# A change to a kernel

A Trainium2 kernel in Tile. Each change is traced through the code before it is run; then its result is given, and at the end why.

## The inputs

From the reference program:

~~~python
D_MODEL = 1024
BATCH = 1
SEQ = 2048
DEPTH = 1
MEM_TOKENS = 256
ROPE_THETA = 10000.0
RMS_EPS = 1e-6
Q_BLOCK = 128
NEG_INF = -1e30
MLA_HEADS = 8
Q_LORA = 256
KV_LORA = 128
MLA_NOPE = 64
MLA_ROPE = 32
MLA_QK = MLA_NOPE + MLA_ROPE
MLA_V = 64
MLA_W = MLA_HEADS * MLA_V
DIFF_HEADS = 4
DIFF_D = 32
DIFF_V = 2 * DIFF_D
DIFF_W = DIFF_HEADS * DIFF_V
MEM_HEADS = 4
MEM_D = 64
MEM_W = MEM_HEADS * MEM_D
D_MIX = MLA_W + DIFF_W + MEM_W
IN_SPLITS = [
    Q_LORA,
    KV_LORA,
    MLA_ROPE,
    DIFF_HEADS * 2 * DIFF_D,
    DIFF_HEADS * 2 * DIFF_D,
    DIFF_W,
    MEM_W,
    D_MIX,
]
D_IN = int(sum(IN_SPLITS))
IN_OFFSETS = [int(v) for v in np.cumsum(IN_SPLITS)[:-1]]
kernel_name = "hymba_mla_diffattn_memory_block"
_drawn_inputs = setup_inputs
def setup_inputs(seed: int = 0) -> dict:
    key = jax.random.key(seed)
    ks = jax.random.split(key, 24)
    f32 = jnp.float32
    def nrm(k, shape, fan_in):
        return jax.random.normal(k, shape, f32) * (fan_in ** -0.5)
    def gain(k, shape):
        return 1.0 + 0.01 * jax.random.normal(k, shape, f32)
    x = jax.random.normal(ks[0], (BATCH, SEQ, D_MODEL), f32)
    mem = jax.random.normal(ks[1], (BATCH, MEM_TOKENS, D_MODEL), f32)
    offsets = jax.random.randint(ks[2], (BATCH, 1), 0, 4096, dtype=jnp.int32)
    positions = offsets + jnp.arange(SEQ, dtype=jnp.int32)[None, :]
    return {
        "x": x,
        "mem": mem,
        "positions": positions,
        "norm_g": gain(ks[3], (DEPTH, D_MODEL)),
        "w_in": nrm(ks[4], (DEPTH, D_MODEL, D_IN), D_MODEL),
        "mla_q_norm_g": gain(ks[5], (DEPTH, Q_LORA)),
        "mla_kv_norm_g": gain(ks[6], (DEPTH, KV_LORA)),
        "w_uq": nrm(ks[7], (DEPTH, Q_LORA, MLA_HEADS * MLA_QK), Q_LORA),
        "w_ukv": nrm(ks[8], (DEPTH, KV_LORA, MLA_HEADS * (MLA_NOPE + MLA_V)), KV_LORA),
        "mla_qn_g": gain(ks[9], (DEPTH, MLA_QK)),
        "mla_kn_g": gain(ks[10], (DEPTH, MLA_QK)),
        "diff_qn_g": gain(ks[11], (DEPTH, DIFF_D)),
        "diff_kn_g": gain(ks[12], (DEPTH, DIFF_D)),
        "diff_lambda": 0.1 * jax.random.normal(ks[13], (DEPTH, 4, DIFF_D), f32),
        "diff_subln_g": gain(ks[14], (DEPTH, DIFF_V)),
        "mem_norm_g": gain(ks[15], (DEPTH, D_MODEL)),
        "w_mem_kv": nrm(ks[16], (DEPTH, D_MODEL, 2 * MEM_W), D_MODEL),
        "mem_qn_g": gain(ks[17], (DEPTH, MEM_D)),
        "mem_kn_g": gain(ks[18], (DEPTH, MEM_D)),
        "w_out": nrm(ks[19], (DEPTH, D_MIX, D_MODEL), D_MIX),
    }
def setup_inputs(seed=0):
    import zlib
    import numpy as np
    out = dict(_drawn_inputs(seed))
    spreads = {}
    factors = {'norm_g': 8.0,
     'mla_q_norm_g': 8.0,
     'mla_kv_norm_g': 8.0,
     'mla_qn_g': 8.0,
     'mla_kn_g': 8.0,
     'diff_qn_g': 8.0,
     'diff_kn_g': 8.0,
     'diff_subln_g': 8.0,
     'mem_norm_g': 8.0,
     'mem_qn_g': 8.0,
     'mem_kn_g': 8.0}
    for name, (base, spread) in spreads.items():
        noise = np.random.default_rng([zlib.crc32(name.encode()), seed]).standard_normal(out[name].shape)
        drawn = base * np.exp(spread * noise) if base else spread * noise
        out[name] = __import__('jax').numpy.asarray(drawn.astype(out[name].dtype))
    for name, factor in factors.items():
        out[name] = (out[name] * factor).astype(out[name].dtype)
    return out
~~~

## The kernel

This version passes the check below. Parts that the changes do not touch are left out, as marked.

~~~python
import math
from contextlib import ExitStack
import numpy as np
import concourse.bass as bass
import concourse.tile as tile
from concourse import mybir
from concourse.masks import make_causal_mask, make_identity, make_lower_triangular
from concourse._compat import with_exitstack
F32 = mybir.dt.float32
F16 = mybir.dt.float16
BF16 = mybir.dt.bfloat16
I32 = mybir.dt.int32
AF = mybir.ActivationFunctionType
ALU = mybir.AluOpType
AX = mybir.AxisListType
P = 128
S = 2048
NT = S // P
NB = 4
DM = 1024
NK = DM // P
EPS = 1e-6
NEG = -1.0e30
WS = 64.0
MS = 32.0
LAM_INIT = 0.8 - 0.6 * math.exp(-0.3 * 0)
def _bc(ap, axis, n):
    ap = ap.unsqueeze(axis)
    shape = list(ap.shape)
    shape[axis] = n
    return ap.broadcast_to(shape)
@with_exitstack
def hybrid_block(ctx: ExitStack, tc: tile.TileContext, x, mem, positions, norm_g, w_in, mla_q_norm_g,
# ... lines 34 to 36 left out
    V, A, G, T, SP = nc.vector, nc.scalar, nc.gpsimd, nc.tensor, nc.sync
    cst = ctx.enter_context(tc.tile_pool(name="cst", bufs=1))
    big = ctx.enter_context(tc.tile_pool(name="big", bufs=22))
    kvp = ctx.enter_context(tc.tile_pool(name="kvp", bufs=5))
    wk = ctx.enter_context(tc.tile_pool(name="wk", bufs=1))
    sm = ctx.enter_context(tc.tile_pool(name="sm", bufs=2))
    dr = ctx.enter_context(tc.tile_pool(name="dr", bufs=1, space=bass.MemoryType.DRAM))
    ps_p = ctx.enter_context(tc.tile_pool(name="ps_p", bufs=2, space=bass.MemoryType.PSUM))
    ps_e = ctx.enter_context(tc.tile_pool(name="ps_e", bufs=3, space=bass.MemoryType.PSUM))
    ps_s = ctx.enter_context(tc.tile_pool(name="ps_s", bufs=2, space=bass.MemoryType.PSUM))
    ps_v = ctx.enter_context(tc.tile_pool(name="ps_v", bufs=1, space=bass.MemoryType.PSUM))
    def stack(shape, name):
        return wk.tile(shape, F16, tag="s2", name=name, bufs=6)
    def bigt(shape, name):
        return big.tile(shape, F16, tag="big", name=name)
    ident = cst.tile([P, P], BF16, name="ident")
    make_identity(nc, ident)
    mask_t = cst.tile([P, P], BF16, name="mask_t")
    make_lower_triangular(nc, mask_t, val=NEG, diag=False)
    mask_e = cst.tile([P, P], BF16, name="mask_e")
    make_causal_mask(nc, mask_e, mask_val=NEG)
    mz = [cst.tile([P, 100], F16, name=f"mz{i}") for i in range(2)]
    for z in mz:
        G.memset(z, 0.0)
    mhalf = cst.tile([P, 1], F32, name="mhalf")
    G.memset(mhalf, -0.5)
    halfpi = cst.tile([P, 1], F32, name="halfpi")
    G.memset(halfpi, math.pi / 2)
    def gain_cols(src, n, name, scale=None, eng=None):
        t = cst.tile([P, n], F32, name=name)
        (eng or SP).dma_start(t, src[0].rearrange("(k p) -> p k", p=P))
        if scale is not None:
            V.tensor_scalar_mul(t, t, scale)
        return t
    def gain_row(src, n, name):
        t = cst.tile([P, n], F32, name=name)
        SP.dma_start(t, src.broadcast_to([P, n]))
        return t
    gx = gain_cols(norm_g, NK, "gx", WS)
    gm = gain_cols(mem_norm_g, NK, "gm", WS, G)
    def rstd_of(ss, shape, name, tag="rstd", eps=EPS):
        r = sm.tile([P, 32 if tag == "rstd" else 8], F32, tag=tag, name=name)
        n = int(np.prod(shape))
        rv = r[:, 0:n]
        if len(shape) == 2:
            rv = rv.rearrange("p (a b) -> p a b", b=shape[1])
        G.tensor_scalar(rv, ss, eps, None, ALU.add)
        m = mhalf
        if len(shape) == 2:
            m = m.unsqueeze(2)
        G.tensor_tensor(rv, rv, m.broadcast_to([P] + list(shape)), ALU.pow)
        return rv
    def stage(name, pool=None):
        if pool is big:
            return big.tile([P, DM], F32, tag="big", name=name)
        if pool is kvp:
            return kvp.tile([P, DM], F32, tag="kT", name=name)
        return wk.tile([P, DM], F32, tag="f4", name=name, bufs=2)
    turned = []
    MPACE = 3
    PACE, NPACE = 6, 6
    def load(dst, src, pace=PACE):
        if 0 < len(turned) < 2 * NPACE:
            with tc.issue_after(turned[max(0, len(turned) - pace)].ins):
                SP.dma_start(dst, src)
        else:
            SP.dma_start(dst, src)
    def fetch_rows(src, name, pool=None, pace=PACE):
        xt = stage(f"xt_{name}", pool)
        load(xt, src, pace)
        return xt
    def turn(dst, src):
        for h in range(2):
            ps = ps_e.tile([P, 512], F32, tag="pe", name="pt")
            for k in range(4):
                T.matmul(ps[:, k * P:k * P + P], lhsT=src[:, (4 * h + k) * P:(4 * h + k + 1) * P], rhs=ident,
                         start=(k == 0), stop=(k == 3), skip_group_check=True)
            d = dst[:, 4 * h:4 * h + 4].rearrange("p k c -> p (k c)")
            last = V.tensor_copy(d, ps) if h else A.activation(d, ps, AF.Copy)
        return last
    def normed_t(xt, name, on_pe=False):
        hi = stack([P, DM], f"xh_{name}")
        ss = sm.tile([P, 1], F32, tag="ss1", name=f"ss_{name}")
        A.activation(hi, xt, AF.Square, scale=1.0 / math.sqrt(DM), accum_out=ss)
        r = rstd_of(ss, [1], f"r_{name}", "rstd_x")
        A.activation(hi, xt, AF.Copy, scale=r)
        ht = bigt([P, 2, NK, P], f"ht_{name}")
        turned.append(turn(ht[:, 0], hi) if on_pe else SP.dma_start_transpose(ht[:, 0], hi))
        lo = stack([P, DM], f"xl_{name}")
        V.scalar_tensor_tensor(lo, xt, r, hi, ALU.mult, ALU.subtract)
        turned.append(turn(ht[:, 1], lo) if on_pe else SP.dma_start_transpose(ht[:, 1], lo))
        return ht
    def load_w(w, cols, gains, name, out, pool=None, ahead=2, pace=PACE):
        n = sum(c for _, c in cols)
        kpu = 2 if n > 256 else 4
        def fetch(i):
            st = stage(f"wst_{name}{i}", pool).rearrange("p (k c) -> p k c", k=2)
            at = 0
            for c0, c in cols:
                load(st[:, :, at:at + c], w[0, 2 * i * P:(2 * i + 2) * P, c0:c0 + c].rearrange("(k p) c -> p k c", p=P), pace)
                at += c
            return st
        sts = [fetch(i) for i in range(ahead - 1)]
        yield 1.0
        for i in range(NK // 2):
            if i + ahead - 1 < NK // 2:
                sts.append(fetch(i + ahead - 1))
                yield 1.0
            st = sts[i]
            if 2 * i % kpu == 0:
                wt = bigt([P, kpu, 2, 1024 // kpu], f"w_{name}{i}")
            for k in range(2):
                g = gains[:, 2 * i + k:2 * i + k + 1]
                dst = wt[:, (2 * i + k) % kpu]
                A.activation(dst[:, 0, :n], st[:, k, :n], AF.Copy, scale=g)
                V.scalar_tensor_tensor(dst[:, 1, :n], st[:, k, :n], g, dst[:, 0, :n], ALU.mult, ALU.subtract)
                out.append(dst)
            yield 1.0
    def project(ps, ht, units, n):
        for k in range(NK):
            wt = units[k]
            T.matmul(ps[:, :n], lhsT=ht[:, 0, k], rhs=wt[:, 0, :n], start=(k == 0), stop=False)
            T.matmul(ps[:, :n], lhsT=ht[:, 0, k], rhs=wt[:, 1, :n], start=False, stop=False)
            T.matmul(ps[:, :n], lhsT=ht[:, 1, k], rhs=wt[:, 0, :n], start=False, stop=(k == NK - 1))
    def project_block(hts, units, n, dst):
        for t in range(4):
            ps = ps_p.tile([P, 512], F32, tag="pp", name="pp")
            project(ps, hts[t], units, n)
            A.activation(dst[:, t, 0:n], ps[:, :n], AF.Copy, scale=1.0 / WS)
            yield 0.01 * n
    def new_qkv(name):
        return wk.tile([P, 4, 256], F32, tag="qkv", name=name, bufs=2)
    def tmp4(name):
        return wk.tile([P, 1024], F32, tag="t4", name=name, bufs=2)
    top = tc.cur_priority
    tc.cur_priority = top + 1000
    g_mk = gain_row(mem_kn_g, 64, "g_mk")
    g_mq = gain_row(mem_qn_g, 64, "g_mq")
    V.tensor_tensor(g_mk, g_mk, g_mq, ALU.mult)
    mk = []
    mv = kvp.tile([P, 2, 4, 130], F16, tag="V", name="mv", bufs=5)
    mem_left = [0]
    def mem_kv():
        units = []
        xts = []
        for t in range(2):
            xts.append(fetch_rows(mem[0, t * P:(t + 1) * P, :], f"m{t}", big, MPACE))
            yield 1.0
        yield from load_w(w_mem_kv, [(0, 512)], gm, "mkv", units, kvp, pace=MPACE)
        hts = []
        for t in range(2):
            hts.append(normed_t(xts[t], f"m{t}"))
            yield 1.0
        kv = tmp4("mem_kv").rearrange("p (t c) -> p t c", t=2)
        for t in range(2):
            ps = ps_p.tile([P, 512], F32, tag="pp", name="pp")
            project(ps, hts[t], units, 512)
            A.activation(kv[:, t, :], ps, AF.Copy, scale=1.0 / WS)
            yield 5.0
        sq = tmp4("mem_sq")[:, 0:512].rearrange("p (t c) -> p t c", t=2)
        A.activation(sq, kv[:, 0:2, 0:256], AF.Square, scale=1.0 / 8.0)
        ss = sm.tile([P, 8], F32, tag="yss", name="mem_ss")
# ... lines 199 to 206 left out
        s2 = stack([P, 8, 128], "mem_s2")
        A.activation(s1, _bc(kn, 2, 2), AF.Copy)
        V.tensor_tensor(s2[:, :, 0:64], kn, s1[:, :, 0, :], ALU.subtract)
        G.memset(s2[:, :, 64:128], MS)
        mk12 = kvp.tile([P, 2, 2, 4, P], F16, tag="kT", name="mk12")
# ... lines 212 to 214 left out
        vv = kv[:, 0:2, 256:512].rearrange("p t (h d) -> p t h d", d=64)
        A.activation(mv[:, :, :, 0:64], vv, AF.Copy)
        V.tensor_tensor(mv[:, :, :, 65:129], vv, mv[:, :, :, 0:64], ALU.subtract)
        G.memset(mv[:, :, :, 64:65], WS)
        mem_left.clear()
        yield 1.0
    cos_t = cst.tile([P, NT, 16], F32, name="cos_t")
    sin_t = cst.tile([P, NT, 16], F32, name="sin_t")
    def rope_tables():
# ... lines 224 to 239 left out
        magic = 12582912.0
        V.tensor_scalar(k, ang, 1.0 / math.pi, magic, ALU.mult, ALU.add)
        V.tensor_scalar_sub(k, k, magic)
        p1 = 201.0 / 64.0
# ... lines 244 to 246 left out
        p3 = math.pi - p1 - p2
        V.scalar_tensor_tensor(r, k, -p1, ang, ALU.mult, ALU.add)
        V.scalar_tensor_tensor(r, k, -p2, r, ALU.mult, ALU.add)
        V.scalar_tensor_tensor(r, k, -p3, r, ALU.mult, ALU.add)
        V.tensor_scalar(h, k, 0.5, -0.25, ALU.mult, ALU.add)
        V.tensor_scalar_add(h, h, magic)
        V.tensor_scalar_sub(h, h, magic)
        V.scalar_tensor_tensor(h, h, -2.0, k, ALU.mult, ALU.add)
        V.tensor_scalar(h, h, -2.0, 1.0, ALU.mult, ALU.add)
        V.scalar_tensor_tensor(w2[:, 0:256], r, -1.0, r, ALU.mult, ALU.max)
        A.activation(w2[:, 256:512], r, AF.Sin)
# ... lines 258 to 264 left out
    g_n = cst.tile([P, 64], F32, name="g_n")
    V.tensor_tensor(g_n, g_q[:, 0:64], g_k[:, 0:64], ALU.mult)
    g_wo = cst.tile([P, 1], F32, name="g_wo")
# ... lines 268 to 274 left out
    lams = cst.tile([P, 2], F32, name="lams")
    neglam = cst.tile([P, 1], F32, name="neglam")
# ... lines 277 to 280 left out
    V.tensor_scalar_sub(neglam, neglam, LAM_INIT)
    tc.cur_priority = top
    def rope_tabs(b, g, name):
        tb = wk.tile([P, 2, 4, 32], F32, tag="rtab", name=f"rt_{name}", bufs=1)
        c = cos_t[:, 4 * b:4 * b + 4, :]
        s = sin_t[:, 4 * b:4 * b + 4, :]
        g1, g2 = _bc(g[:, 0:16], 1, 4), _bc(g[:, 16:32], 1, 4)
        G.tensor_tensor(tb[:, 0, :, 0:16], c, g1, ALU.mult)
        G.tensor_tensor(tb[:, 0, :, 16:32], c, g2, ALU.mult)
        G.tensor_tensor(tb[:, 1, :, 0:16], s, g2, ALU.mult)
        G.tensor_tensor(tb[:, 1, :, 16:32], s, g1, ALU.mult)
        return tb
    def rope(dst, src, tb, nh, eng, name):
        tmp = tmp4(f"rtmp_{name}")[:, 0:128 * nh].rearrange("p (t h d) -> p t h d", t=4, d=32)
        C = _bc(tb[:, 0], 2, nh)
        Sn = _bc(tb[:, 1], 2, nh)
        eng.tensor_tensor(dst, src, C, ALU.mult)
        eng.tensor_tensor(tmp[..., 0:16], src[..., 16:32], Sn[..., 0:16], ALU.mult)
        eng.tensor_tensor(tmp[..., 16:32], src[..., 0:16], Sn[..., 16:32], ALU.mult)
        eng.tensor_tensor(dst[..., 0:16], dst[..., 0:16], tmp[..., 0:16], ALU.subtract)
        eng.tensor_tensor(dst[..., 16:32], dst[..., 16:32], tmp[..., 16:32], ALU.add)
    def rope_in_place(q, tb, nh, eng, tmp):
        tmp = tmp.rearrange("p (t h d) -> p t h d", t=4, d=32)
        C = _bc(tb[:, 0], 2, nh)
        Sn = _bc(tb[:, 1], 2, nh)
        eng.tensor_tensor(tmp[..., 0:16], q[..., 16:32], Sn[..., 0:16], ALU.mult)
        eng.tensor_tensor(tmp[..., 16:32], q[..., 0:16], Sn[..., 16:32], ALU.mult)
        eng.tensor_tensor(q, q, C, ALU.mult)
        eng.tensor_tensor(q[..., 0:16], q[..., 0:16], tmp[..., 0:16], ALU.subtract)
        eng.tensor_tensor(q[..., 16:32], q[..., 16:32], tmp[..., 16:32], ALU.add)
    zsc = dr.tile([3, P, NT, 2 * P], F32, name="zsc")
    part = dr.tile([P, NT, DM], F32, name="part")
    ysc = dr.tile([P, NB, 8, 1024], F16, name="ysc")
    hts = []
    def put_v(vt, ps):
        A.activation(vt[:, :, 0:64], ps, AF.Copy, scale=1.0 / WS)
        V.scalar_tensor_tensor(vt[:, :, 65:129], ps, 1.0 / WS, vt[:, :, 0:64], ALU.mult, ALU.subtract)
    def put_gate(z, ps):
        A.activation(z, ps, AF.Tanh, scale=0.5 / WS)
        V.scalar_tensor_tensor(z, z, 1.0, ps, ALU.add, ALU.mult)
    def new_qb(shape, name):
        return wk.tile(shape, F16, tag="qB", name=name, bufs=5)
    ready = set()
    EB = 1
    RP = 400
    class Step:
        pass
    def est_block(st, i, nmap, mrow, lhs, rhs):
        b = st.b
        mx = sm.tile([P, nmap, 4, 2], F32, tag="mx", name=f"mx{i}_{st.name}", bufs=2)
        fold = b >= EB
        for m in range(nmap):
            for t in range(4):
                if fold and t % 2 == 0:
                    er = wk.tile([P, 2, 512], BF16, tag="er", name="er", bufs=1)
                for c in range(b + 1):
                    ps = ps_e.tile([P, 512], F32, tag="pe", name="pe")
                    n = (4 if c < b else t + 1) * P
                    T.matmul(ps[:, 0:n], lhsT=lhs(m, t), rhs=rhs(m, c, n // P), start=True, stop=c < b)
                    if c == b:
                        T.matmul(ps[:, t * P:n], lhsT=ident, rhs=mask_e, start=False, stop=True)
                    if not fold:
                        V.reduce_max(mx[:, m, t, c:c + 1], ps[:, 0:n], axis=AX.X)
                    elif c == 0:
                        A.activation(er[:, t % 2], ps, AF.Copy)
                    else:
                        ec = wk.tile([P, 512], BF16, tag="ec", name="ec", bufs=4)
                        A.activation(ec[:, 0:n], ps[:, 0:n], AF.Copy)
                        V.tensor_tensor(er[:, t % 2, 0:n], er[:, t % 2, 0:n], ec[:, 0:n], ALU.max)
                    yield 0.5
                if fold and t % 2:
                    for n in (256, 128, 64):
                        V.tensor_tensor(er[:, :, 0:n], er[:, :, 0:n], er[:, :, n:2 * n], ALU.max)
                    V.reduce_max(mx[:, m, t - 1:t + 1, 0], er[:, :, 0:64], axis=AX.X)
            z = mz[0]
            mz.reverse()
            tc.cur_priority -= RP
            V.tensor_scalar_mul(z[:, 96:100], mx[:, m, :, 0], -1.0 / MS)
            ps = ps_e.tile([P, 512], F32, tag="pe", name="pr")
            for t in range(4):
                T.matmul(ps[0:97, t * P:t * P + P], lhsT=z[:, t:t + 97], rhs=ident, start=(t == 0), stop=(t == 3),
                         skip_group_check=True)
            A.activation(mrow(m), ps[96:97, :].rearrange("p (t k) -> p t k", k=P), AF.Copy)
            tc.cur_priority += RP
            yield 0.0
    def prep_d(st, units):
        g, b, nm = st.g, st.b, st.name
        qk = new_qkv(f"qkv_{nm}")[:, :, 0:256]
        vt = kvp.tile([P, 4, 2, 130], F16, tag="V", name=f"V_{nm}", bufs=5)
        st.z = wk.tile([P, 4, P], F32, tag="zt", name=f"zt_{nm}", bufs=3)
        G.memset(vt[:, :, :, 64:65], 1.0)
        for t in range(4):
            ps = ps_p.tile([P, 512], F32, tag="pp", name="pp")
            project(ps, hts[4 * b + t], units, 512)
            A.activation(qk[:, t], ps[:, 0:256], AF.Copy, scale=1.0 / WS)
            put_v(vt[:, t], ps[:, 256:384].rearrange("p (h d) -> p h d", d=64))
            put_gate(st.z[:, t], ps[:, 384:512])
            yield 5.1
        sq = tmp4(f"sq_{nm}")
        A.activation(sq.rearrange("p (t c) -> p t c", t=4), qk, AF.Square, scale=1.0 / math.sqrt(32))
        yield 1.0
        ss = sm.tile([P, 32], F32, tag="ss", name=f"ss_{nm}")
        V.reduce_sum(ss, sq.rearrange("p (a d) -> p a d", d=32), axis=AX.X)
        yield 1.0
        for w, gain in ((1, g_dk), (0, g_dq)):
            r4 = qk[:, :, 128 * w:128 * w + 128].rearrange("p t (m d) -> p t m d", d=32)
            rope_in_place(r4, rope_tabs(b, gain, f"{nm}{w}"), 4, V, sq[:, 512 * w:512 * w + 512])
            if w:
                r = rstd_of(ss, [32], f"r_{nm}").rearrange("p (t m) -> p t m", m=8)
            yield 2.0
        yield 1.0
        yield 1.0
        yield 1.0
        kT = kvp.tile([P, 2, 4, 2, P], F16, tag="kT", name=f"kT_{nm}")
        st.qs, st.qB = [], []
        for w in (1, 0):
            r3 = qk[:, :, 128 * w:128 * w + 128]
            r4 = r3.rearrange("p t (m d) -> p t m d", d=32)
            V.tensor_tensor(r4, r4, _bc(r[:, :, 4 * w:4 * w + 4], 3, 32), ALU.mult)
            yield 1.0
            for i in range(2):
                dst = stack([P, 4, 2, 4, 32], f"s{w}{i}_{nm}")
                src = r4[:, :, 2 * i:2 * i + 2, :]
                G.memset(dst[:, :, :, 3, :], MS if w else 0.0)
                at_hi, at_lo = ((0, 2), 1) if w else ((0, 1), 2)
                for k in at_hi:
                    A.activation(dst[:, :, :, k, :], src, AF.Copy)
                V.tensor_tensor(dst[:, :, :, at_lo, :], src, dst[:, :, :, 0, :], ALU.subtract)
                if w:
                    out = kT[:, i].rearrange("p t m k -> p (t m) k")
                else:
                    qB = new_qb([P, 4, 2, P], f"qB{i}_{nm}")
                    st.qB.append(qB)
                    out = qB.rearrange("p t m k -> p (t m) k")
                SP.dma_start_transpose(out, dst.rearrange("p t m r d -> p (t m r d)"))
                yield 1.0
        st.kTs = st.prev.kTs + [kT] if st.b else [kT]
        st.Vs = st.prev.Vs + [vt] if st.b else [vt]
        yield 1.0
        yield 1.0
        for i in range(2):
            yield from est_block(st, i, 2, lambda m: st.qB[i][96:97, :, m, :], lambda m, t: st.qB[i][0:96, t, m, :],
                                 lambda m, c, n: st.kTs[c][0:96, i, 0:n, m, :])
            ready.add((st.name, i))
            yield 1.0
    class Map:
        def __init__(self, scale, scores, vtile, njt, diag0, unit, done):
            self.scale, self.scores, self.vtile, self.njt, self.diag0 = scale, scores, vtile, njt, diag0
            self.unit, self.done = unit, done
        def cost(self, j):
            return self.unit * (4 - max(0, j - self.diag0)) / 4
        def head(self, j):
            t0 = max(0, j - self.diag0)
            n = (4 - t0) * P
            ps = ps_s.tile([P, 512], F32, tag="st", name="st")
            self.scores(ps, j, t0, n, j >= self.diag0)
            p32 = wk.tile([P, 512], F32, tag="p32", name="p32", bufs=4)
            plo = wk.tile([P, 512], F16, tag="plo", name="plo", bufs=4)
            phi = p32.bitcast(BF16).rearrange("p (n t) -> p n t", t=2)[:, :, 1]
            A.activation(p32[:, :n], ps[:, :n], AF.Exp, scale=self.scale)
            V.tensor_tensor(plo[:, :n], p32[:, :n], phi[:, :n], ALU.subtract)
            return t0, phi, plo
        def tail(self, j, t0, phi, plo):
            if j == 0:
                self.pv = ps_v.tile([P, 4, P], F32, tag="pv", name="pv")
            pvv, vt = self.pv, self.vtile(j)
            for t in range(t0, 4):
                c = slice((t - t0) * P, (t - t0 + 1) * P)
                T.matmul(pvv[:, t, 0:65], lhsT=phi[:, c], rhs=vt[:, 0:65], start=(j == 0 and t == 0), stop=False,
                         skip_group_check=True)
                T.matmul(pvv[:, t, 0:64], lhsT=phi[:, c], rhs=vt[:, 65:129], start=False, stop=False, skip_group_check=True)
            if self.late is not None:
                self.low(*self.late)
            self.late = (j, t0, plo)
            if j < self.njt - 1:
                return None
            self.low(*self.late)
            rl = sm.tile([P, 4], F32, tag="rl", name="rl", bufs=4)
            V.reciprocal(rl, pvv[:, :, 64])
            return self.done(pvv[:, :, 0:64], rl)
        late = None
        def low(self, j, t0, plo):
            pvv, vt = self.pv, self.vtile(j)
            for t in range(t0, 4):
                c = slice((t - t0) * P, (t - t0 + 1) * P)
                last["pv"] = T.matmul(pvv[:, t, 0:65], lhsT=plo[:, c], rhs=vt[:, 0:65], start=False,
                                      stop=(j == self.njt - 1), skip_group_check=True)
    def new_ys(ct, b):
        return wk.tile([P, 2, 4, P], F16, tag="ys", name=f"ys{ct}_{b}", bufs=1)
    def finish(st, y, ct, ys, keep=False):
        b = st.b
        A.activation(ys[:, 0], y, AF.Copy)
        yield 1.0
        V.tensor_tensor(ys[:, 1], y, ys[:, 0], ALU.subtract)
        yt = wk.tile([P, 2, 4, P], F16, tag="yt", name=f"yt{ct}_{b}", bufs=1)
# ... lines 476 to 478 left out
        else:
            SP.dma_start(ysc[:, b, ct, :], yt.rearrange("p h t k -> p (h t k)"))
            stored.add((b, ct))
        yield 1.0
    last = {}
    stored = set()
    def await_y(b, cs):
        while any((b, c) not in stored for c in cs):
            yield 0.5
    def maps_d(st):
        b = st.b
        y = wk.tile([P, 4, 2, 64], F32, tag="y", name=f"y_{st.name}", bufs=2)
        maps = []
        for m in range(4):
            h = m // 2
            def scores(ps, j, t0, n, diag, m=m, h=h):
                T.matmul(ps[:, :n], lhsT=st.kTs[j // 4][0:97, h, j % 4, m % 2, :], rhs=st.qB[h][0:97, t0:4, m % 2, :],
                         start=True, stop=not diag)
                if diag:
                    T.matmul(ps[:, 0:P], lhsT=ident, rhs=mask_t, start=False, stop=True)
            def done(o, rl, m=m, h=h):
                if m % 2 == 0:
                    V.tensor_tensor(y[:, :, h, :], o, _bc(rl, 2, 64), ALU.mult)
                    return None
                V.tensor_scalar_mul(rl, rl, neglam)
                for t in range(4):
                    V.scalar_tensor_tensor(y[:, t, h, :], o[:, t, :], rl[:, t:t + 1], y[:, t, h, :], ALU.mult, ALU.add)
                return post_d(st, y) if m == 3 else None
            maps.append(Map(1.0 / math.sqrt(32), scores, lambda j, h=h: st.Vs[j // 4][:, j % 4, h, :], 4 * b + 4, 4 * b,
                            0.6, done))
        return maps
    def post_d(st, y):
        y8 = y.rearrange("p t h d -> p (t h) d")
        ss = sm.tile([P, 8], F32, tag="yss", name=f"yss_{st.name}")
# ... lines 513 to 526 left out
    def prep_m(st, units):
        b, nm = st.b, st.name
        qkv = new_qkv(f"qkv_{nm}")[:, :, 0:256]
        for t in range(4):
            ps = ps_p.tile([P, 512], F32, tag="pp", name="pp")
            project(ps, hts[4 * b + t], units, 512)
            A.activation(qkv[:, t], ps[:, 0:256], AF.Copy, scale=1.0 / WS)
            zt = wk.tile([P, 256], F32, tag="zc", name=f"zc2{b}{t}", bufs=2)
# ... lines 535 to 539 left out
        A.activation(sq, qkv, AF.Square, scale=1.0 / 8.0)
        yield 1.0
        ss = sm.tile([P, 32], F32, tag="ss", name=f"ss_{nm}")
# ... lines 543 to 551 left out
        st.qA = kvp.tile([P, 2, 4, 2, P], F16, tag="kT", name=f"qA_{nm}")
        st.qs, st.qB = [], []
# ... lines 554 to 562 left out
    def est_m(st):
        b, nm = st.b, st.name
# ... lines 565 to 568 left out
        mx = sm.tile([P, 2, 4, 2], F32, tag="mx", name=f"mx_{nm}", bufs=2)
        for i in range(2):
            for t in range(4):
                ps = ps_e.tile([P, 512], F32, tag="pe", name="pe")
# ... lines 573 to 582 left out
    def maps_m(st):
        maps = []
        ys = {}
        st.z = []
        for i in range(2):
            z = wk.tile([P, 4, P], F32, tag="zt", name=f"zt_{st.name}{i}", bufs=3)
            SP.dma_start(z, zsc[2, :, 4 * st.b:4 * st.b + 4, P * i:P * i + P])
            st.z.append(z)
        for h in range(4):
            def scores(ps, j, t0, n, diag, h=h):
                T.matmul(ps, lhsT=mk[0][:, j, h, :], rhs=st.qA[:, h // 2, :, h % 2, :], start=True, stop=False)
                T.matmul(ps, lhsT=mk[1][:, j, h, :], rhs=st.qB[h // 2][:, :, h % 2, :], start=False, stop=True)
            def done(o, rl, h=h):
                hp, i = h // 2, h % 2
                if i == 0:
                    ys[hp] = wk.tile([P, 4, 2, 64], F32, tag="y", name=f"y_{st.name}{hp}", bufs=2)
                V.tensor_tensor(ys[hp][:, :, i, :], o, _bc(rl, 2, 64), ALU.mult)
                return post_y(st, ys[hp], st.z[hp], 6 + hp) if i else None
            maps.append(Map(1.0 / 8.0, scores, lambda j, h=h: mv[:, j, h, :], 2, 2, 0.8, done))
        return maps
    def post_y(st, y, z, ct):
        yf = y.rearrange("p t h d -> p t (h d)")
        V.tensor_tensor(yf, yf, z, ALU.mult)
        yield 1.0
        yield from finish(st, yf, ct, new_ys(ct, st.b), keep=st.name == steps[-1].name)
    def gates(b, chunk, units):
        for t in range(4):
            ps = ps_p.tile([P, 512], F32, tag="pp", name="pp")
            project(ps, hts[4 * b + t], units, 256)
            zt = wk.tile([P, 256], F32, tag="zc", name=f"zc{chunk}{b}{t}", bufs=2)
            A.activation(zt, ps[:, 0:256], AF.Tanh, scale=0.5 / WS)
            V.scalar_tensor_tensor(zt, zt, 1.0, ps[:, 0:256], ALU.add, ALU.mult)
            SP.dma_start(zsc[chunk, :, 4 * b + t, :], zt)
            yield 2.6
# ... lines 617 to 619 left out
    lkv_d = dr.tile([P, NB, 1024], F16, name="lkv_d")
    lq_d = dr.tile([P, NB, 2048], F16, name="lq_d")
    def f16_tmp(name):
        return tmp4(name).bitcast(F16)
    def kv_latents():
        units = []
        yield from load_w(w_in, [(256, 160)], gx, "lk", units)
        for b in range(NB):
# ... lines 628 to 633 left out
            ss = sm.tile([P, 4], F32, tag="ssl", name=f"sslk{b}")
            sk = cst.tile([P, 4], F32, name=f"sskr{b}")
# ... lines 636 to 640 left out
            kr = cst.tile([P, 4, 32], F32, name=f"krot{b}")
# ... lines 642 to 646 left out
            s2 = stack([P, 4, 2, 128], f"lk{b}")
            A.activation(s2[:, :, 0, :], kl[:, :, 0:128], AF.Copy)
            V.tensor_tensor(s2[:, :, 1, :], kl[:, :, 0:128], s2[:, :, 0, :], ALU.subtract)
            lt = f16_tmp(f"lkt{b}")[:, 0:1024]
# ... lines 651 to 656 left out
    def q_latents():
        units = []
        yield from load_w(w_in, [(0, 256)], gx, "lq", units)
        for b in range(NB):
            ql = new_qkv(f"ql{b}")[:, :, 0:256]
            yield from project_block(hts[4 * b:4 * b + 4], units, 256, ql)
            sq = tmp4(f"lsq{b}").rearrange("p (t c) -> p t c", t=4)
            A.activation(sq, ql, AF.Square, scale=1.0 / 16.0)
            yield 1.0
            ss = sm.tile([P, 4], F32, tag="ssl", name=f"sslq{b}")
# ... lines 667 to 673 left out
            for i in range(2):
                s1 = stack([P, 2, 2, 256], f"lq{i}{b}")
                src = ql[:, 2 * i:2 * i + 2]
                A.activation(s1[:, :, 0, :], src, AF.Copy)
                V.tensor_tensor(s1[:, :, 1, :], src, s1[:, :, 0, :], ALU.subtract)
                SP.dma_start_transpose(lt[:, 8 * i:8 * i + 8], s1.rearrange("p t h c -> p (t h c)"))
                yield 0.5
            SP.dma_start(lq_d[:, b, :], lt.rearrange("p a k -> p (a k)"))
        lat_left.remove(1)
    wuq, wukv = [], []
    lat_q, lat_kv = [], []
    def load_a_weights():
        while lat_left:
            yield 0.5
        for i in range(2):
            lk = bigt([P, 2, 4, 2, P], f"latk{i}")
            SP.dma_start(lk.rearrange("p b t h k -> p b (t h k)"), lkv_d[:, 2 * i:2 * i + 2, :])
            lat_kv.append(lk)
        for b in range(NB):
            lq = bigt([P, 4, 2, 2, P], f"latq{b}")
# ... lines 694 to 698 left out
        for src, rows, n, gains, dst, name in ((w_uq, 2, 768, gq, wuq, "uq"), (w_ukv, 1, 1024, gkv, wukv, "ukv")):
            for c in range(rows):
                f = wk.tile([P, 1024], F32, tag="f4", name=f"f_{name}{c}", bufs=2)
                SP.dma_start(f[:, :n], src[0, c * P:(c + 1) * P, :])
                yield 1.0
                wt = bigt([P, 2, 1024], f"w_{name}{c}")
                gcol = gains[:, c:c + 1]
                if dst is wuq:
                    A.activation(wt[:, 0, :n], f[:, :n], AF.Copy, scale=gcol)
                    V.scalar_tensor_tensor(wt[:, 1, :n], f[:, :n], gcol, wt[:, 0, :n], ALU.mult, ALU.subtract)
                else:
                    fs = f.rearrange("p (g h w d) -> p g w h d", h=2, w=2, d=64)
                    ws = wt.rearrange("p x (g w h d) -> p x g w h d", h=2, w=2, d=64)
                    for k in range(2):
                        A.activation(ws[:, 0, :, k], fs[:, :, k], AF.Copy, scale=gcol)
                        V.scalar_tensor_tensor(ws[:, 1, :, k], fs[:, :, k], gcol, ws[:, 0, :, k], ALU.mult, ALU.subtract)
                dst.append(wt)
                yield 1.0
    AB = [int(c) for c in str(13)]
    def new_v(b, nm):
        if b in AB:
            return bigt([P, 4, 2, 130], f"V_{nm}")
        return kvp.tile([P, 4, 2, 130], F16, tag="V", name=f"V_{nm}", bufs=5)
    def prep_a(st):
        g, b, nm = st.g, st.b, st.name
# ... lines 724 to 727 left out
        vt = new_v(b, nm)
        G.memset(vt[:, :, :, 64:65], WS)
        for t in range(4):
            ps = ps_p.tile([P, 512], F32, tag="pp", name="pp")
            q0, k0 = 192 * g, 256 * g
            first = True
            for c in range(2):
                for hx, hw in ((0, 0), (0, 1), (1, 0)):
                    T.matmul(ps[:, 0:192], lhsT=lat_q[b][:, t, hx, c, :], rhs=wuq[c][:, hw, q0:q0 + 192], start=first,
                             stop=False, skip_group_check=True)
                    first = False
            for i, (hx, hw) in enumerate(((0, 0), (0, 1), (1, 0))):
                T.matmul(ps[:, 192:448], lhsT=lat_kv[b // 2][:, b % 2, t, hx, :], rhs=wukv[0][:, hw, k0:k0 + 256],
                         start=False, stop=(i == 2), skip_group_check=True)
            A.activation(q[:, t], ps[:, 0:192].rearrange("p (h d) -> p h d", d=96), AF.Copy, scale=1.0 / WS)
            A.activation(kn[:, t, :, 0:64], ps[:, 192:320].rearrange("p (h d) -> p h d", d=64), AF.Copy, scale=1.0 / WS)
            put_v(vt[:, t], ps[:, 320:448].rearrange("p (h d) -> p h d", d=64))
            yield 1.6
        sqt = tmp4(f"sqq_{nm}")
        sq = sqt[:, 0:768].rearrange("p (t h d) -> p t h d", t=4, d=96)
        ss = sm.tile([P, 2, 8], F32, tag="ssa", name=f"ss_{nm}")
        for i, m in enumerate((sqt, knt)):
            sk = m[:, 768:1024].rearrange("p (t h d) -> p t h d", t=2, d=64)
            A.activation(sk, kn[:, 2 * i:2 * i + 2, :, 0:64], AF.Square, scale=1.0 / math.sqrt(96))
            V.reduce_sum(ss[:, 1, 4 * i:4 * i + 4], sk.rearrange("p t h d -> p (t h) d"), axis=AX.X)
        A.activation(sq, q, AF.Square, scale=1.0 / math.sqrt(96))
# ... lines 754 to 758 left out
        s4 = ss[:, 1, :].rearrange("p (t h) -> p t h", h=2)
        G.tensor_tensor(s4, s4, _bc(ss_kr[b], 2, 2), ALU.add)
        r = rstd_of(ss.rearrange("p a b -> p (a b)"), [16], f"r_{nm}")
        rq = r[:, 0:8].rearrange("p (t h) -> p t h", h=2)
# ... lines 763 to 771 left out
        kT = bigt([P, 2, 4, 2, P], f"kT_{nm}") if b in AB else kvp.tile([P, 2, 4, 2, P], F16, tag="kT", name=f"kT_{nm}")
        st.qs, st.qB = [], []
        for h in range(2):
            ks = stack([P, 4, 2, P], f"ks{h}_{nm}")
            A.activation(ks[:, :, 0, 0:96], kn[:, :, h], AF.Copy)
            lo = V.tensor_tensor(ks[:, :, 1, 0:96], kn[:, :, h], ks[:, :, 0, 0:96], ALU.subtract)
            with tc.issue_after(lo.ins):
                V.memset(ks[:, :, :, 96:128], MS)
            SP.dma_start_transpose(kT[:, h].rearrange("p t l k -> p (t l) k"), ks.rearrange("p t l d -> p (t l d)"))
            yield 1.0
            qs = stack([P, 2, 4, P], f"qs{h}_{nm}")
            A.activation(qs[:, 0, :, 0:96], q[:, :, h], AF.Copy)
            lo = V.tensor_tensor(qs[:, 1, :, 0:96], q[:, :, h], qs[:, 0, :, 0:96], ALU.subtract)
            with tc.issue_after(lo.ins):
                V.memset(qs[:, :, :, 96:128], 0.0)
            st.qB.append(new_qb([P, 2, 4, P], f"qB{h}_{nm}"))
            SP.dma_start_transpose(st.qB[h].rearrange("p l t k -> p (l t) k"), qs.rearrange("p l t d -> p (l t d)"))
            yield 1.0
        st.kTs = st.prev.kTs + [kT] if b else [kT]
        st.Vs = st.prev.Vs + [vt] if b else [vt]
        yield 1.0
        yield 1.0
        for h in range(2):
            yield from est_block(st, h, 1, lambda m: st.qB[h][96:97, 0, :, :], lambda m, t: st.qB[h][0:96, 0, t, :],
                                 lambda m, c, n: st.kTs[c][0:96, h, 0:n, 0, :])
            ready.add((nm, h))
            yield 1.0
    def maps_a(st):
        b = st.b
        g = st.g
        assert g // 2 not in z_left
        st.z = wk.tile([P, 4, P], F32, tag="zt", name=f"zt_{st.name}", bufs=3)
        SP.dma_start(st.z, zsc[g // 2, :, 4 * b:4 * b + 4, P * (g % 2):P * (g % 2) + P])
        y = wk.tile([P, 4, 2, 64], F32, tag="y", name=f"y_{st.name}", bufs=2)
        maps = []
        for h in range(2):
            def scores(ps, j, t0, n, diag, h=h):
                kt = st.kTs[j // 4]
                q = st.qB[h]
                T.matmul(ps[:, :n], lhsT=kt[0:97, h, j % 4, 0, :], rhs=q[0:97, 0, t0:4, :], start=True, stop=False)
                T.matmul(ps[:, :n], lhsT=kt[0:96, h, j % 4, 0, :], rhs=q[0:96, 1, t0:4, :], start=False, stop=False)
                T.matmul(ps[:, :n], lhsT=kt[0:96, h, j % 4, 1, :], rhs=q[0:96, 0, t0:4, :], start=False, stop=not diag)
                if diag:
                    T.matmul(ps[:, 0:P], lhsT=ident, rhs=mask_t, start=False, stop=True)
            def done(o, rl, h=h):
                V.tensor_tensor(y[:, :, h, :], o, _bc(rl, 2, 64), ALU.mult)
                return post_y(st, y, st.z, st.g) if h else None
            maps.append(Map(1.0 / math.sqrt(96), scores, lambda j, h=h: st.Vs[j // 4][:, j % 4, h, :], 4 * b + 4, 4 * b,
                            1.0, done))
        return maps
    wout = {}
    def load_wout(cs):
        for c in cs:
            f = wk.tile([P, 1024], F32, tag="f4", name=f"f_wo{c}", bufs=2)
            SP.dma_start(f, w_out[0, c * P:(c + 1) * P, :])
            yield 1.0
            wt = bigt([P, 2, 1024], f"wo{c}")
            s = g_wo if c in (4, 5) else WS
            A.activation(wt[:, 0, :], f, AF.Copy, scale=s)
            V.scalar_tensor_tensor(wt[:, 1, :], f, s, wt[:, 0, :], ALU.mult, ALU.subtract)
            wout[c] = wt
            yield 1.0
    def y_pair(b, c):
        yt = bigt([P, 2, 2, 512], f"yl{b}{c}")
        SP.dma_start(yt.rearrange("p c h k -> p (c h k)"), ysc[:, b, c:c + 2, :].rearrange("p c n -> p (c n)"))
        return yt
    def out_tile(yt, t, hf, acc):
        ps = ps_p.tile([P, 512], F32, tag="pp", name="pp")
        tk = slice(P * t, P * t + P)
        o = slice(512 * hf, 512 * hf + 512)
        n = len(yt)
        for i, (c, y) in enumerate(yt):
            T.matmul(ps, lhsT=y[:, 0, tk], rhs=wout[c][:, 0, o], start=(i == 0), stop=False)
            T.matmul(ps, lhsT=y[:, 0, tk], rhs=wout[c][:, 1, o], start=False, stop=False)
            T.matmul(ps, lhsT=y[:, 1, tk], rhs=wout[c][:, 0, o], start=False, stop=(i == n - 1))
        V.scalar_tensor_tensor(acc, ps, 0.5 / WS, acc, ALU.mult, ALU.add)
    def out_dm():
        yield from load_wout(range(4, 8))
        for b in range(NB):
            yield from await_y(b, range(4, 8))
            yts = [y_pair(b, 4), y_pair(b, 6)]
            yt = [(4 + i, yts[i // 2][:, i % 2]) for i in range(4)]
            for t in range(4):
                i = 4 * b + t
                xr = wk.tile([P, DM], F32, tag="f4", name=f"xr{i}", bufs=2)
# ... lines 857 to 861 left out
                SP.dma_start(part[:, i, :], xr)
        yield from load_wout(range(0, 4))
    def out_a(b):
        yield from await_y(b, range(0, 4))
        yts = [y_pair(b, 0), y_pair(b, 2)]
        yt = [(i, yts[i // 2][:, i % 2]) for i in range(4)]
        for t in range(4):
            i = 4 * b + t
            xr = wk.tile([P, DM], F32, tag="f4", name=f"xa{i}", bufs=2)
# ... lines 871 to 876 left out
    HELD = 4
    def out_last():
        b = NB - 1
        yield from await_y(b, range(0, 3))
        y01 = y_pair(b, 0)
        y2 = bigt([P, 2, 2, 512], "yl_last")
# ... lines 883 to 885 left out
        for t in range(4):
            acc = big.tile([P, DM], F32, tag="big", name=f"acc{t}")
# ... lines 888 to 913 left out
    units = {"m": [], "d": []}
    started = []
    def d_prep(st):
        if st.b == 0 and st.g:
            units["d"] = []
            yield from load_w(w_in, d_cols[st.g], gx, f"d{st.g}", units["d"])
        while len(units["d"]) < NK:
            yield 0.5
        yield from prep_d(st, units["d"])
    def d_feed():
        rope_tables()
        yield from load_w(w_in, d_cols[0], gx, "d0", units["d"])
    def x_feed():
        while not started:
            yield 0.5
        xt = fetch_rows(x[0, 4 * P:5 * P, :], "x4")
        for i in range(4, NT):
            nx = fetch_rows(x[0, P * i + P:P * i + 2 * P, :], f"x{i + 1}") if i + 1 < NT else None
            hts.append(normed_t(xt, f"x{i}"))
            xt = nx
            yield 1.0
    def m_prep(st):
        b = st.b
        if b == 0:
            def row(i):
                xts.append(fetch_rows(x[0, P * i:P * i + P, :], f"x{i}", big))
            def norm(i):
                hts.append(normed_t(xts[i], f"x{i}", True))
# ... lines 942 to 967 left out
    def a_prep(st):
        if st.g == 0 and st.b == 0:
            yield from load_a_weights()
        yield from prep_a(st)
    def z_feed(chunk):
        zu = []
        yield from load_w(w_in, [z_cols[chunk]], gx, f"z{chunk}", zu)
        for b in range(NB):
            yield from gates(b, chunk, zu)
        z_left.remove(chunk)
    steps = []
# ... lines 979 to 996 left out
    for st in steps:
# ... lines 998 to 1000 left out
    class Task:
        def __init__(self, gen, total, lo, hi, knee=None):
            self.gen, self.cum = gen, 0.0
            self.points = [(0.0, lo), knee or (0.0, lo), (total, hi)]
        def key(self):
            i = 1 if self.cum >= self.points[1][0] else 0
            (c0, p0), (c1, p1) = self.points[i:i + 2]
            return p0 + (p1 - p0) * min(1.0, (self.cum - c0) / (c1 - c0))
        def advance(self):
            try:
                self.cum += next(self.gen)
                return True
            except StopIteration:
                return False
    LEAD = 11.0
    POST = 8.0
    START = -60.0
    prep_q, lo = [], START
    for st in steps:
# ... lines 1020 to 1039 left out
    def unit_list():
        for st in steps:
            while (st.name, 0) not in ready:
                yield None
            c = 0.0
            maps = st.maps(st)
            for k, mp in enumerate(maps):
                while (st.name, 2 * k // len(maps)) not in ready:
                    yield None
                for j in range(mp.njt):
                    yield st, mp, j, at[st.name] + c
                    c += mp.cost(j)
    FP = 150
    QP = 200
    EP = 200
    DEPTH = 2
    ulist = unit_list()
    heads, posts = [], []
    def more_heads():
        while len(heads) < DEPTH:
            u = next(ulist, None)
            if u is None:
                return
            st, mp, j, p0 = u
            heads.append((mp, j, p0, mp.head(j)))
# ... lines 1065 to 1102 left out
_INS = ['x', 'mem', 'positions', 'norm_g', 'w_in', 'mla_q_norm_g', 'mla_kv_norm_g', 'w_uq', 'w_ukv', 'mla_qn_g',
        'mla_kn_g', 'diff_qn_g', 'diff_kn_g', 'diff_lambda', 'diff_subln_g', 'mem_norm_g', 'w_mem_kv', 'mem_qn_g',
        'mem_kn_g', 'w_out']
def kernel(**inputs):
# ... lines 1107 to 1110 left out
    for name in _INS:
        a = np.ascontiguousarray(inputs[name])
        arrays[f"in_{name}_dram"] = a
        args.append(nc.dram_tensor(f"in_{name}_dram", a.shape, mybir.dt.from_np(a.dtype), kind="ExternalInput").ap())
    args.append(nc.dram_tensor("out_0_dram", (1, S, DM), F32, kind="ExternalOutput").ap())
# ... lines 1116 to 1120 left out
~~~

## The check

Each version is built for the chip and then run in the instruction-level simulator with its race detector on. The run must end, and the outputs must be finite and agree with the reference within bounds. A version can fail by a data race, a semaphore race, a deadlock, NaN or inf, wrong values, a read of memory that it has not written, or a refusal by the build. The simulator fills memory that was never written with NaN and refuses most reads of bytes that still belong to an earlier tile. Tile gives a tile its slot at its first write; tiles of one tag take their slots in the order in which the code first writes them, while other ready work may be reordered; a deadlock over slots is found when the kernel is built.

## Change 1, to the kernel above

~~~diff
--- before.py
+++ after.py
@@ -4,7 +4,7 @@
 import concourse.bass as bass
 import concourse.tile as tile
 from concourse import mybir
-from concourse.masks import make_causal_mask, make_identity, make_lower_triangular
+from concourse.masks import make_identity, make_lower_triangular
 from concourse._compat import with_exitstack
 F32 = mybir.dt.float32
 F16 = mybir.dt.float16
@@ -53,9 +53,7 @@
     make_identity(nc, ident)
     mask_t = cst.tile([P, P], BF16, name="mask_t")
     make_lower_triangular(nc, mask_t, val=NEG, diag=False)
-    mask_e = cst.tile([P, P], BF16, name="mask_e")
-    make_causal_mask(nc, mask_e, mask_val=NEG)
-    mz = [cst.tile([P, 100], F16, name=f"mz{i}") for i in range(2)]
+    mz = [cst.tile([P, 100], F16, name=f"mz{i}") for i in range(3)]
     for z in mz:
         G.memset(z, 0.0)
     mhalf = cst.tile([P, 1], F32, name="mhalf")
@@ -157,7 +155,8 @@
             wt = units[k]
             T.matmul(ps[:, :n], lhsT=ht[:, 0, k], rhs=wt[:, 0, :n], start=(k == 0), stop=False)
             T.matmul(ps[:, :n], lhsT=ht[:, 0, k], rhs=wt[:, 1, :n], start=False, stop=False)
-            T.matmul(ps[:, :n], lhsT=ht[:, 1, k], rhs=wt[:, 0, :n], start=False, stop=(k == NK - 1))
+            mm = T.matmul(ps[:, :n], lhsT=ht[:, 1, k], rhs=wt[:, 0, :n], start=False, stop=(k == NK - 1))
+        return mm
     def project_block(hts, units, n, dst):
         for t in range(4):
             ps = ps_p.tile([P, 512], F32, tag="pp", name="pp")
@@ -322,7 +321,14 @@
         return wk.tile(shape, F16, tag="qB", name=name, bufs=5)
     ready = set()
     EB = 1
-    RP = 400
+    pending = []
+    def flush(after):
+        if after is None:
+            while pending:
+                pending.pop(0)()
+        elif pending:
+            with tc.issue_after(after.ins):
+                flush(None)
     class Step:
         pass
     def est_block(st, i, nmap, mrow, lhs, rhs):
@@ -336,9 +342,11 @@
                 for c in range(b + 1):
                     ps = ps_e.tile([P, 512], F32, tag="pe", name="pe")
                     n = (4 if c < b else t + 1) * P
-                    T.matmul(ps[:, 0:n], lhsT=lhs(m, t), rhs=rhs(m, c, n // P), start=True, stop=c < b)
+                    mm = T.matmul(ps[:, 0:n], lhsT=lhs(m, t), rhs=rhs(m, c, n // P), start=True, stop=c < b)
                     if c == b:
-                        T.matmul(ps[:, t * P:n], lhsT=ident, rhs=mask_e, start=False, stop=True)
+                        mm = T.matmul(ps[:, t * P:n], lhsT=mask_t, rhs=ident, start=False, stop=True)
+                    if t == 2 and c == 0:
+                        flush(mm)
                     if not fold:
                         V.reduce_max(mx[:, m, t, c:c + 1], ps[:, 0:n], axis=AX.X)
                     elif c == 0:
@@ -353,16 +361,20 @@
                         V.tensor_tensor(er[:, :, 0:n], er[:, :, 0:n], er[:, :, n:2 * n], ALU.max)
                     V.reduce_max(mx[:, m, t - 1:t + 1, 0], er[:, :, 0:64], axis=AX.X)
             z = mz[0]
-            mz.reverse()
-            tc.cur_priority -= RP
+            mz.append(mz.pop(0))
             V.tensor_scalar_mul(z[:, 96:100], mx[:, m, :, 0], -1.0 / MS)
-            ps = ps_e.tile([P, 512], F32, tag="pe", name="pr")
-            for t in range(4):
-                T.matmul(ps[0:97, t * P:t * P + P], lhsT=z[:, t:t + 97], rhs=ident, start=(t == 0), stop=(t == 3),
-                         skip_group_check=True)
-            A.activation(mrow(m), ps[96:97, :].rearrange("p (t k) -> p t k", k=P), AF.Copy)
-            tc.cur_priority += RP
-            yield 0.0
+            def row(z=z, m=m):
+                ps = ps_e.tile([P, 512], F32, tag="pe", name="pr")
+                for t in range(4):
+                    T.matmul(ps[0:97, t * P:t * P + P], lhsT=z[:, t:t + 97], rhs=ident, start=(t == 0), stop=(t == 3),
+                             skip_group_check=True)
+                A.activation(mrow(m), ps[96:97, :].rearrange("p (t k) -> p t k", k=P), AF.Copy)
+                if m == nmap - 1:
+                    ready.add((st.name, i))
+            pending.append(row)
+            if st.name == steps[-1].name:
+                yield 0.5
+                flush(None)
     def prep_d(st, units):
         g, b, nm = st.g, st.b, st.name
         qk = new_qkv(f"qkv_{nm}")[:, :, 0:256]
@@ -371,7 +383,7 @@
         G.memset(vt[:, :, :, 64:65], 1.0)
         for t in range(4):
             ps = ps_p.tile([P, 512], F32, tag="pp", name="pp")
-            project(ps, hts[4 * b + t], units, 512)
+            flush(project(ps, hts[4 * b + t], units, 512))
             A.activation(qk[:, t], ps[:, 0:256], AF.Copy, scale=1.0 / WS)
             put_v(vt[:, t], ps[:, 256:384].rearrange("p (h d) -> p h d", d=64))
             put_gate(st.z[:, t], ps[:, 384:512])
@@ -419,9 +431,8 @@
         yield 1.0
         yield 1.0
         for i in range(2):
-            yield from est_block(st, i, 2, lambda m: st.qB[i][96:97, :, m, :], lambda m, t: st.qB[i][0:96, t, m, :],
+            yield from est_block(st, i, 2, lambda m, i=i: st.qB[i][96:97, :, m, :], lambda m, t: st.qB[i][0:96, t, m, :],
                                  lambda m, c, n: st.kTs[c][0:96, i, 0:n, m, :])
-            ready.add((st.name, i))
             yield 1.0
     class Map:
         def __init__(self, scale, scores, vtile, njt, diag0, unit, done):
@@ -737,8 +748,9 @@
                              stop=False, skip_group_check=True)
                     first = False
             for i, (hx, hw) in enumerate(((0, 0), (0, 1), (1, 0))):
-                T.matmul(ps[:, 192:448], lhsT=lat_kv[b // 2][:, b % 2, t, hx, :], rhs=wukv[0][:, hw, k0:k0 + 256],
-                         start=False, stop=(i == 2), skip_group_check=True)
+                mm = T.matmul(ps[:, 192:448], lhsT=lat_kv[b // 2][:, b % 2, t, hx, :], rhs=wukv[0][:, hw, k0:k0 + 256],
+                              start=False, stop=(i == 2), skip_group_check=True)
+            flush(mm)
             A.activation(q[:, t], ps[:, 0:192].rearrange("p (h d) -> p h d", d=96), AF.Copy, scale=1.0 / WS)
             A.activation(kn[:, t, :, 0:64], ps[:, 192:320].rearrange("p (h d) -> p h d", d=64), AF.Copy, scale=1.0 / WS)
             put_v(vt[:, t], ps[:, 320:448].rearrange("p (h d) -> p h d", d=64))
@@ -792,9 +804,8 @@
         yield 1.0
         yield 1.0
         for h in range(2):
-            yield from est_block(st, h, 1, lambda m: st.qB[h][96:97, 0, :, :], lambda m, t: st.qB[h][0:96, 0, t, :],
+            yield from est_block(st, h, 1, lambda m, h=h: st.qB[h][96:97, 0, :, :], lambda m, t: st.qB[h][0:96, 0, t, :],
                                  lambda m, c, n: st.kTs[c][0:96, h, 0:n, 0, :])
-            ready.add((nm, h))
             yield 1.0
     def maps_a(st):
         b = st.b
~~~

### Trace

1. The hunks, in order.
- Import: `make_causal_mask` dropped.
- `cst`: `mask_e` removed (256 bytes a partition); `mz` grows from 2 to 3 tiles of [128, 100] F16 (200 bytes each).
- `project`: returns its last matmul.
- `RP` removed; list `pending` and `flush` added.
- `est_block` scores: mask matmul becomes `lhsT=mask_t, rhs=ident`; `flush(mm)` at `t == 2 and c == 0`; tag "pe" of `ps_e` (3 slots).
- `est_block` tail: `mz` rotates; the "pr" matmuls, the write of `mrow(m)` (partition 96 of `qB`) and `ready.add` move into the closure `row`.
- `prep_d`: flush after `project`; `mrow` binds `i=i`; `ready.add` removed.
- `prep_a`: flush after the last matmul; `mrow` binds `h=h`; `ready.add` removed.

2. Does the new mask matmul give the causal mask? In `scores`, `lhsT=ident, rhs=mask_t` adds `mask_t` itself to a tile whose partitions are keys (`lhsT=kt`) and whose columns are queries. Strictly lower triangular NEG masks key > query. In `est_block` the partitions are queries (`lhsT=lhs(m, t)`) and the columns keys. The Trainium skill, "TensorE: Matmul & The Clock Gate", states that a matmul computes the transposed stationary operand times the moving one. The output is `mask_t.T`: out[q, k] = mask_t[k, q], NEG where k > q. Both operands are BF16 [128, 128] in SBUF, written by `make_identity` and `make_lower_triangular` at the top. For t = 0, 2, 3 the output is columns 0:128, 256:384, 384:512, each inside `ps[:, 0:n]`, which the preceding `start=True` matmul wrote. The addition lands on the diagonal block and matches the causal mask.

3. Is `mask_e` still named anywhere? Its only printed reader was the replaced line. `est_m` is partly left out; its scores in `maps_m` carry no mask. The same holds for `RP`: no printed use remains.

4. Do the deferred closures bind the right values? `row(z=z, m=m)` fixes `z` and `m`. `mrow`, `nmap`, `st`, `i` are parameters of that `est_block` call and never reassigned. The lambdas now fix `i=i` and `h=h`. `st.qB` belongs to the step object. Inside `row`, `ps` and `t` are locals, so the `ps` and `t` of the caller are untouched when `flush` returns. `lhs` and `rhs` keep late binding but run only inside the loop trip that made them.

5. When is each row flushed? Differential step, nmap = 2. Call i = 0: m = 0 appends row(0,0); m = 1 flushes it at t = 2, c = 0 and appends row(0,1). Call i = 1: m = 0 flushes row(0,1), giving `ready` (name, 0), and appends row(1,0); m = 1 flushes it and appends row(1,1). Row(1,1) stays until the next `flush`. MLA step, nmap = 1: row h = 0 is flushed at t = 2 of h = 1; row h = 1 at t = 0 of the next `prep_a`. `c == 0` occurs for every b, since `range(b + 1)` starts at 0. In the last step `flush(None)` follows each append after one yield. Each `est_block` map flushes before it appends, so one generator leaves at most one row pending.

6. Can `z` be overwritten before its deferred reader is traced? `V.tensor_scalar_mul(z[:, 96:100], ...)` writes z0, z1, z2, z0. The row that reads z0 is traced before the next append, two writes ahead of the return to z0. Tile then orders the later write after that read. `est_m` may also take `mz[0]`; those lines are left out. After z0 is taken the list is [z1, z2, z0]. One `mz.reverse()` gives [z0, z2, z1], so an unchanged `est_m` could take z0 on its second use. Whether row(1,1) is pending then depends on step order: `prep_m` has no flush. The printed hints put the memory steps first: `m_prep` at b == 0 norms the first rows of x, and `x_feed` waits on `started`. The printed lines do not show an overwrite.

7. Is partition 96 of `qB` written before `scores` reads `[0:97]`? `unit_list` holds a map until `(st.name, 2 * k // len(maps))` is in `ready`. Differential: k = 0, 1 need index 0; k = 2, 3 need index 1. `ready.add` now sits under `m == nmap - 1`, after the `A.activation(mrow(m), ...)`, and `pending.pop(0)` keeps m = 0 ahead of m = 1. So the row write is traced before every head that reads it. The bytes were also written earlier by `dma_start_transpose`, with zeros from the memsets of `dst[..., 3, :]` and `qs[..., 96:128]`. The estimate matmuls read only `[0:96]`.

8. Do the "pe" slots close a cycle? Order at t = 2, c = 0: `pe` tile A is written by `mm`, then `pr` tile B by four matmuls, then the ScalarE copy from B, then the reader of A. Two tiles are live out of 3 slots, in separate banks. B depends on `z`, which depends on `mx` of the earlier map, whose `pe` tiles all had their readers traced earlier. For b >= 1, A's reader needs `er`, allocated at t = 2 before the loop and released by readers of the previous pair. The `issue_after` edge points from `mm` to later TensorE instructions, in trace order. In `prep_d` and `prep_a` the flush sits between a `ps_p` group and its evacuation; the `start=True` of `pr` clears bits in a `ps_e` bank only. For b = 0 the flush follows the mask matmul; for b = 2, c = 0 the group has `stop=True` already.

9. Can the trace stall on a row never flushed? Row(1,1) of a differential step needs a later `prep_d`, `prep_a` or `est_block`. Before `prep_a` of g = 0, b = 0, `load_a_weights` loops on `while lat_left`, emptied by the latent feeds, which print no dependence on `ready`. `unit_list` yields None while it lacks the entry. The driver that advances the next prep is left out, as is the step order.

10. Do slots of "qB", "kT", "V" change? The next `prep_a` flush comes after `vt = new_v(b, nm)` and its memset. If that slot belongs to a tile read by heads traced later, those heads need `pr`, which is behind `mm` on TensorE. `mm` reads `lat_kv` and `wukv` and writes `ps_p`, not `vt`. At t = 0 its `pp` slot comes from earlier work, not from this `put_v`. No cycle through `vt` appears. Lifetimes in "qB" (5 slots) are unchanged in count: the flush precedes the next step's `new_qb` calls.

11. Removed `RP` and `yield 0.0`: priority and pacing only; Tile derives the waits from accesses. The Trainium skill, "VectorE: DVE Perf Modes", warns that a same-engine read after write needs a semaphore; `mx` to `z` on VectorE is a tracked tile dependency. Space: minus 256, plus about 200 bytes a partition, no growth.

12. Weighing. No certain fault appears in the printed lines. Possible ones rest on unseen code: a slot deadlock or stalled driver (steps 9, 10), then `z` reuse in `est_m` (step 6). The riskiest new access is the deferred write to `qB[96:97]`, closed by `if m == nmap - 1: ready.add((st.name, i))` after that write. The version is expected to pass.

Verdict before the run: it passes the check (chance of passing: 76 in 100).

### Result

The version passed the check. It also gave the right result on a Trainium2 chip.

## Why change 1 passed

A near version produced NaN or inf:

~~~text
NonfiniteError: dt.float32@st_3085_set:[[512, 128], [1, 512]]_acted has 4824 nonfinite elements, 7.36083984375%
~~~

From that version to this one:

~~~diff
--- before.py
+++ after.py
@@ -432,5 +432,5 @@
         yield 1.0
         for i in range(2):
-            yield from est_block(st, i, 2, lambda m: st.qB[i][96:97, :, m, :], lambda m, t: st.qB[i][0:96, t, m, :],
+            yield from est_block(st, i, 2, lambda m, i=i: st.qB[i][96:97, :, m, :], lambda m, t: st.qB[i][0:96, t, m, :],
                                  lambda m, c, n: st.kTs[c][0:96, i, 0:n, m, :])
             yield 1.0
@@ -805,5 +805,5 @@
         yield 1.0
         for h in range(2):
-            yield from est_block(st, h, 1, lambda m: st.qB[h][96:97, 0, :, :], lambda m, t: st.qB[h][0:96, 0, t, :],
+            yield from est_block(st, h, 1, lambda m, h=h: st.qB[h][96:97, 0, :, :], lambda m, t: st.qB[h][0:96, 0, t, :],
                                  lambda m, c, n: st.kTs[c][0:96, h, 0:n, 0, :])
             yield 1.0
~~~

The fragile place is the deferred write `A.activation(mrow(m), ps[96:97, :]...)`. It now runs inside `row`, called by a later `flush`, after the loop that built `mrow` may have advanced. `lambda m, i=i` and `lambda m, h=h` fix the index at creation. What they prevent is Python's late binding of closure variables; the argument rests on the code, not on a fact of the chip.

Without the binding, the row appended last in call `h = 0` is flushed at `t == 2 and c == 0` of call `h = 1` and goes to `st.qB[1]`. Partition 96 of `st.qB[0]` keeps the zero from `V.memset(qs[:, :, :, 96:128], 0.0)`. In `prep_d`, row (0, 1) is misdirected the same way. `ready.add((st.name, i))` uses the parameter of `est_block`, so the head is still released. `scores` then subtracts no row maximum. With gains multiplied by 8.0, the scaled scores likely exceed the fp32 range of `AF.Exp`. The message reports 4824 nonfinite elements of the 128 × 512 at an activation on a tile named `st`, likely the Exp in `head`; it names neither head nor step.

The original kernel had the unbound lambdas too, but called `mrow(m)` within the same loop trip. The version with the bound lambdas also gave the right result on the chip.

The trace in hindsight. The forecast was right. Step 4 decided it: "The lambdas now fix `i=i` and `h=h`". It did not follow what the unbound form would do, and step 12 credited the `ready.add` line, a second protection of the same write. Steps 3, 6 and 9 rested on left-out lines (`est_m`, the step list, the driver), and step 6 guessed that the memory steps come first. Step 8 omitted `ec`; step 10 followed `vt` and the count of "qB" slots, but named "kT" without checking it. The result settles these doubts: no leftover `mask_e` or `RP` was reached, no `z` overwrite showed, the driver did not stall, and the build found no slot deadlock. The passing version shows neither possible fault ranked in step 12.

To carry over. When a change moves the tracing of an instruction into a closure that is called later, check every lambda it calls for loop variables read at call time, and run the loop by hand to the point of the deferred call. When the row that misses its write already holds zeros, no unwritten-read error is raised; here the fault surfaced as nonfinite values at a later activation.
